# A change to a kernel

A Trainium2 kernel in Tile. Each change is traced through the code before it is run; then its result is given, and at the end why.

## The inputs

From the reference program:

~~~python
D_MODEL = 1024
BATCH = 1
SEQ = 128
DEPTH = 2
DEC_BATCH = 1
DEC_SEQ = 512
PAST_LEN = 128
GRID_W = 64
HEAD_DIM = 64
A_HEADS = 8
A_DK = HEAD_DIM
A_DV = HEAD_DIM
A_W = A_HEADS * A_DV
CONV_K = 5
CHUNK = 64
B_HEADS = 8
B_KV = 2
C_HEADS = 8
C_KV = 2
WINDOW = 128
QBLOCK = 128
D_FF = 4 * D_MODEL
ROPE_THETA = 10000.0
EPS = 1e-6
IN_SIZES = (3 * A_W, A_W, 2 * A_HEADS, 2 * A_HEADS,
            B_HEADS * HEAD_DIM, B_KV * HEAD_DIM, B_KV * HEAD_DIM,
            C_HEADS * HEAD_DIM, C_KV * HEAD_DIM, C_KV * HEAD_DIM, 3 * D_MODEL)
IN_COLS = sum(IN_SIZES)
kernel_name = "hybrid_flow_prefix_gdn_gqa_swa"
~~~

The reference program's inputs, by name, type and shape:

~~~text
x_prompt: float32 [1, 128, 1024]
x_sample: float32 [1, 512, 1024]
cache_k_glob: float32 [1, 2, 128, 2, 64]
cache_v_glob: float32 [1, 2, 128, 2, 64]
cache_k_win: float32 [1, 2, 128, 2, 64]
cache_v_win: float32 [1, 2, 128, 2, 64]
state_delta: float32 [1, 2, 2, 8, 64, 64]
c: float32 [1, 1024]
c_ctx: float32 [1024]
w_mod: float32 [2, 1024, 6144]
b_mod: float32 [2, 6144]
ln1: float32 [2, 1024]
ln2: float32 [2, 1024]
w_in: float32 [2, 1024, 6688]
conv_qkv: float32 [2, 5, 1536]
a_log: float32 [2, 2, 8]
dt_bias: float32 [2, 2, 8]
a_norm: float32 [2, 64]
qk_norm: float32 [2, 4, 64]
sink: float32 [2, 8]
w_br_a: float32 [2, 512, 1024]
w_br_b: float32 [2, 512, 1024]
w_br_c: float32 [2, 512, 1024]
w_o: float32 [2, 1024, 1024]
w_ff1: float32 [2, 1024, 4096]
w_ff2: float32 [2, 4096, 1024]
~~~

## The kernel

This version passes the check below. Parts that the changes do not touch are left out, as marked.

~~~python
from contextlib import ExitStack
import numpy as np
import concourse.bass as bass
import concourse.tile as tile
from concourse import mybir
from concourse._compat import with_exitstack
F32 = mybir.dt.float32
F32R = mybir.dt.float32r
BF16 = mybir.dt.bfloat16
U32 = mybir.dt.uint32
AF = mybir.ActivationFunctionType
ALU = mybir.AluOpType
AX = mybir.AxisListType
P = 128
DM = 1024
NT = 640
NL = 512
HALF = 320
DEPTH = 2
DFF = 4096
KC = 8
EPS = 1e-6
NEG = -1e30
C_ID, C_TRF, C_TRB, C_ONE, C_T64, C_I64, C_SEL, C_QM = 0, 128, 256, 384, 512, 640, 704, 706
C_N = 708
M_GDN, M_BND, M_N = 0, 192, 448
R_ALOG, R_DT, R_QKN, R_SNK = 0, 16, 32, 288
R_N = 296
SLOT = (0, 1, 3, 4, 5)
S_CACHE = 2
A_LN = [2.0 / (2 * i + 1) for i in range(9)]
def bc(ap, axis, n):
    a = ap.unsqueeze(axis)
    shape = list(a.shape)
    shape[axis] = n
    return a.broadcast_to(shape)
@with_exitstack
def kernel_body(ctx: ExitStack, tc: tile.TileContext, d: dict, dbg: dict | None = None):
    nc = tc.nc
    PE, ACT, DVE, POOL = nc.tensor, nc.scalar, nc.vector, nc.gpsimd
    def pool(name, side="left", bufs=1):
        return tc.tile_pool(name=name, bufs=bufs, side=side, reuse_waits="tile")
    cp = ctx.enter_context(tc.tile_pool(name="cp", bufs=1))
    wp = ctx.enter_context(tc.tile_pool(name="wp", bufs=3))
    psum = {}
    def psum_phase(name, **tags):
        if psum:
            psum["stk"].close()
        psum["stk"] = ExitStack()
        psum["pool"] = psum["stk"].enter_context(
            tc.tile_pool(name=name, bufs=1, space=bass.MemoryType.PSUM, reuse_waits="tile"))
        psum["tags"] = tags
    ctx.callback(lambda: psum["stk"].close())
    dp = ctx.enter_context(tc.tile_pool(name="dp", bufs=1, space=bass.MemoryType.DRAM))
    def dump(name, ap):
        if dbg is not None and name in dbg:
            nc.sync.dma_start(out=dbg[name], in_=ap)
    def bank(shape, tag="m", dt=F32):
        return psum["pool"].tile(shape, dt, name=tag, tag=tag, bufs=psum["tags"][tag])
# ... lines 60 to 63 left out
    MUL, ADD, SUB = ALU.mult, ALU.add, ALU.subtract
    cst = cp.tile([P, C_N], F32, name="cst")
# ... lines 66 to 73 left out
    identb = cp.tile([P, P], BF16, name="identb")
    DVE.tensor_copy(identb, ident)
    mraw = wp.tile([P, M_N], F32, name="wraw", tag="wraw", bufs=3)
    nc.sync.dma_start(out=mraw, in_=d["msk"])
    mskb = cp.tile([P, 3, 64], BF16, name="mskb")
    DVE.tensor_copy(mskb, mraw[:, M_GDN:M_GDN + 192].rearrange("p (d i) -> p d i", d=3))
    bandb = cp.tile([P, 2, P], BF16, name="bandb")
    DVE.tensor_copy(bandb, mraw[:, M_BND:M_BND + 256].rearrange("p (d i) -> p d i", d=2))
    ones1 = cp.tile([P, 1], F32, name="ones1")
    DVE.memset(ones1, 1.0)
    mhalf = cp.tile([P, 16], F32, name="mhalf")
    DVE.memset(mhalf, -0.5)
    def low():
        return tc.high_priority(offset=-4000)
    def split(hi, lo, src, lo_eng=None):
        ACT.copy(hi, src)
        (lo_eng or DVE).tensor_tensor(out=lo, in0=src, in1=hi.bitcast(F32), op=SUB)
    def load_w(src, pl, bufs, lo_eng=None):
        n, c = src.shape[1], src.shape[2]
        raw = wp.tile([P, n, c], F32, name="wraw", tag="wraw", bufs=3)
        wh = pl.tile([P, n, c], F32R, name="wh", tag="wh", bufs=bufs)
        wl = pl.tile([P, n, c], F32R, name="wl", tag="wl", bufs=bufs)
        nc.sync.dma_start(out=raw, in_=src)
        split(wh, wl, raw, lo_eng or POOL)
        return wh, wl
    def mm3(ps, wh, wl, xh, xl, first, last):
        PE.matmul(ps, lhsT=wh, rhs=xh, start=first, stop=False)
        PE.matmul(ps, lhsT=wh, rhs=xl, start=False, stop=False)
        PE.matmul(ps, lhsT=wl, rhs=xh, start=False, stop=last)
    def wcols(w, n, a=0, b=P):
        return [w[0][:, k, a:b] for k in range(n)], [w[1][:, k, a:b] for k in range(n)]
    def gemm_fm(w, xh, xl, half, tag="gm"):
        wh, wl = w
        ps = bank([P, HALF], tag)
        s = slice(half * HALF, half * HALF + HALF)
        n = len(wh)
        for k in range(n):
            mm3(ps, wh[k], wl[k], xh[:, k, s], xl[:, k, s], k == 0, k == n - 1)
        return ps
    def powm(out, in_):
        ptt(out=out, in0=in_, in1=mhalf[:, :in_.shape[1]], op=ALU.pow)
    def tanh_half(out, in_):
        ACT.activation(out, in_, AF.Tanh, scale=0.5)
    cc = cp.tile([P, KC, 2], F32, name="cc")
    nc.sync.dma_start(out=cc, in_=d["cc"])
    cth = cp.tile([P, KC, 2], F32, name="cth")
    tanh_half(cth, cc)
    csil = cp.tile([P, KC, 32], F32, name="csil")
# ... lines 122 to 125 left out
    for l in range(DEPTH):
        L = {}
        L["mod"] = cp.tile([P, 48, 2], F32, name=f"mod{l}")
        L["A"] = cp.tile([P, 2, KC, 2], F32, name=f"A{l}")
        L["g1h"] = cp.tile([P, KC, 2], F32, name=f"g1h{l}")
        lay.append(L)
    def mod_unit(l, u):
        L = lay[l]
        ps = bank([P, P], "m")
        for k2 in range(4):
            raw = wp.tile([P, 2, 512], F32, name="wraw", tag="wraw", bufs=3)
# ... lines 137 to 141 left out
        sb = wp.tile([P, P], F32, name="modsb", tag="modsb", bufs=2)
# ... lines 143 to 154 left out
    SEGS = {0: [(0, HALF, 0)], 1: [(HALF, NL, 0), (NL, NT, 1)]}
    GRPS = {0: [(0, 128), (128, 256), (256, 320)], 1: [(320, 384), (384, 512), (512, 640)]}
    def norm(l, n, half, x, hh, hl, npool):
        L = lay[l]
        t0, t1 = half * HALF, half * HALF + HALF
        sh = L["mod"][:, (0 if n == 0 else 24):(8 if n == 0 else 32)]
        acc = npool.tile([P, HALF], F32, name="nacc", tag="nacc", bufs=2)
        for k in range(KC):
            if k == 0:
                ACT.activation(acc, x[:, k, t0:t1], AF.Square)
            else:
                sq = npool.tile([P, HALF], F32, name="nsq", tag="nsq", bufs=2)
# ... lines 167 to 169 left out
        var = npool.tile([P, 3], F32, name="nvar", tag="nvar", bufs=2)
# ... lines 171 to 175 left out
        rstd = npool.tile([P, 3], F32, name="nrstd", tag="nrstd", bufs=2)
# ... lines 177 to 181 left out
        for k in range(KC):
            tmp = npool.tile([P, HALF], F32, name="ntmp", tag="ntmp", bufs=3)
# ... lines 184 to 189 left out
    x_spill = dp.tile([P, KC, NT], F32, name="x_spill")
    a_spill = dp.tile([4, P, NT], F32, name="a_spill")
    t_spill = dp.tile([6, 5, P, 256], F32, name="t_spill")
    g_spill = dp.tile([24, P, NT], F32, name="g_spill")
    hp_ = ctx.enter_context(tc.tile_pool(name="hp", bufs=1, side="right"))
    xpool = ExitStack()
    xp = xpool.enter_context(pool("xp0", "right"))
    x = xp.tile([P, KC, NT], F32, name="x")
# ... lines 198 to 200 left out
    def load_params(l, names):
        shapes = {"b_mod": [P, 48], "ln": [P, 2, KC], "rows": [P, R_N], "conv": [P, 12, 5], "an": [P, 1]}
        for n in names:
            lay[l][n] = cp.tile(shapes[n], F32, name=f"{n}{l}", tag=n, bufs=1 if n == "rows" else 2)
            nc.sync.dma_start(out=lay[l][n], in_=d[n][l])
    psum_phase("ps_in", gm=2, m=4)
    for l in range(DEPTH):
        L = lay[l]
# ... lines 209 to 213 left out
        hh = hp_.tile([P, KC, NT], F32R, name="hh", tag="hh")
        hl = hp_.tile([P, KC, NT], F32R, name="hl", tag="hl")
# ... lines 216 to 225 left out
        def gemm_tm(pieces, t, ps):
            sl = slice(t * P, t * P + P)
            for k in range(KC):
                w = pieces[k // 4]
                PE.matmul(ps, lhsT=hh[:, k, sl], rhs=w[0][:, k % 4], start=(k == 0), stop=False)
                PE.matmul(ps, lhsT=hl[:, k, sl], rhs=w[0][:, k % 4], start=False, stop=False)
                PE.matmul(ps, lhsT=hh[:, k, sl], rhs=w[1][:, k % 4], start=False, stop=(k == KC - 1))
        WB, NG = 3, 8
        GB = dict(cb=2, fraw=2, fgt=2, tm=6, gss=2, grs=2, sv=4, Y=2, wm=5, bb=5, qe=5, op=5)
        psum_phase(f"ps_gd{l}", gm=2, s2=1, m=4)
        gd = ExitStack()
        gp = gd.enter_context(pool(f"gd{l}", "left"))
        def gtile(shape, tag, dt=F32):
            return gp.tile(shape, dt, name=tag, tag=tag, bufs=GB.get(tag, 1))
        def gdn_feat(hp):
            sk = gtile([P, 3, 642], "sk")
            for i in range(3):
                cb = gtile([P, 646], "cb")
                for a, b in ((0, 2), (514, 516), (644, 646)):
                    POOL.memset(cb[:, a:b], 0.0)
                w = wcols(load_w(d["w_fm"][l, hp * 3 + i], gp, WB), KC)
                for half in range(2):
                    ps = gemm_fm(w, hh, hl, half)
                    if half == 0:
                        ACT.copy(cb[:, 2:322], ps)
                    else:
                        ACT.copy(cb[:, 322:514], ps[:, 0:192])
                        ACT.copy(cb[:, 516:644], ps[:, 192:320])
                acc = sk[:, i]
                ci = (4 + hp, hp, 8 + hp)[i]
                ACT.mul(acc, cb[:, 0:642], L["conv"][:, ci, 0:1])
                for j in range(1, 5):
                    stt(out=acc, in0=cb[:, j:j + 642], scalar=L["conv"][:, ci, j:j + 1], in1=acc, op0=MUL, op1=ADD)
                th = gtile([P, 642], "so")
                tanh_half(th, acc)
                stt(out=acc, in0=th, scalar=1.0, in1=acc, op0=ADD, op1=MUL)
            return sk
        def tm_unit(blk):
            pieces = [load_w(d["w_tm"][l, blk, i], gp, WB) for i in range(2)]
            for t in range(5):
                ps = bank([P, 256], "gm")
                with low():
                    gemm_tm(pieces, t, ps)
                raw = gtile([P, 256], "fraw")
                ACT.copy(raw, ps)
                nc.sync.dma_start(out=t_spill[blk, t], in_=raw)
        def gate_unit(j):
            w = wcols(load_w(d["w_fm"][l, 16 + j], gp, WB), KC)
            gt = gtile([P, NT], "fgt")
            for half in range(2):
                s = slice(half * HALF, half * HALF + HALF)
                with low():
                    ps = gemm_fm(w, hh, hl, half)
                tanh_half(gt[:, s], ps)
            nc.sync.dma_start(out=g_spill[j], in_=gt)
# ... lines 281 to 283 left out
        if l == 0:
            mods = [(0.5, mod_unit, (i // 12, i % 12)) for i in range(4, 24)]
            step = len(units) / len(mods)
            for i, u in enumerate(mods):
                units.insert(i + int((i + 1) * step), u)
        total = sum(u[0] for u in units)
        credit = [0.0]
        def fill(share):
            credit[0] += share * total
            while units and credit[0] >= units[0][0] - 1e-6:
                n, f, a = units.pop(0)
                credit[0] -= n
                f(*a)
        sk0 = gdn_feat(0)
        ba = gtile([P, 5, 32], "ba")
        wba = load_w(d["w_ba"][l], gp, WB)
        for t in range(5):
            ps = bank([P, 32], "gm")
            sl = slice(t * P, t * P + P)
            for k in range(KC):
                PE.matmul(ps, lhsT=hh[:, k, sl], rhs=wba[0][:, k], start=(k == 0), stop=False)
                PE.matmul(ps, lhsT=hl[:, k, sl], rhs=wba[0][:, k], start=False, stop=False)
                PE.matmul(ps, lhsT=hh[:, k, sl], rhs=wba[1][:, k], start=False, stop=(k == KC - 1))
            ACT.copy(ba[:, t], ps)
        X = gtile([P, 2, 2, 5, 8], "ee")
        bar = ba.rearrange("p t (a d h) -> p a d t h", a=2, d=2)
        ts(out=X[:, 0], in0=bar[:, 0], scalar1=-1.0, scalar2=None, op0=MUL)
        dtr = row[:, R_DT:R_DT + 16].rearrange("p (d h) -> p d h", d=2)
        tt(out=X[:, 1], in0=bar[:, 1], in1=bc(dtr, 2, 5), op=ADD)
        Xf = X.rearrange("p a d t h -> p (a d t h)")
        sa, su, sz, s2 = (gtile([P, 160], n) for n in ("kgb", "qeg", "kq", "gi"))
        sp = gtile([P, 2, 2, 5, 8], "rm")
        spf = sp.rearrange("p a d t h -> p (a d t h)")
        ACT.activation(sa, Xf, AF.Abs)
        ACT.activation(su, sa, AF.Exp, scale=-1.0)
        ts(out=sa, in0=su, scalar1=2.0, scalar2=None, op0=ADD)
        DVE.reciprocal(out=sa, in_=sa)
        tt(out=sz, in0=su, in1=sa, op=MUL)
        tt(out=s2, in0=sz, in1=sz, op=MUL)
        ts(out=sa, in0=s2, scalar1=A_LN[8], scalar2=None, op0=MUL)
        for i in range(7, 0, -1):
            stt(out=sa, in0=sa, scalar=A_LN[i], in1=s2, op0=ADD, op1=MUL)
# ... lines 326 to 329 left out
        lnb = gtile([P, 2, 5, 8], "lnb")
        ts(out=lnb, in0=sp[:, 0], scalar1=-1.0, scalar2=None, op0=MUL)
        g = gtile([P, 2, 5, 8], "g")
        for dd in range(2):
# ... lines 334 to 337 left out
        for dd in range(2):
            gr = g[:, dd].rearrange("p t h -> p (t h)")
            PE.matmul(pgc[:, 0, dd], lhsT=tri[dd], rhs=gr, start=True, stop=True)
            PE.matmul(pgc[:, 1, dd], lhsT=onesc, rhs=gr, start=True, stop=True)
            for c in range(2):
                PE.matmul(gs[64 * dd:64 * dd + 64, c], lhsT=onesc[:, 64 * c:64 * c + 64], rhs=gr,
                          start=True, stop=True)
        gc = gtile([P, 2, 5, 8], "gc")
        DVE.tensor_copy(gc.rearrange("p d t h -> p d (t h)"), pgc[:, 0])
        c3 = gtile([P, 3, 5, 8], "c3")
        tt(out=c3[:, 0:2], in0=gc, in1=lnb, op=SUB)
        ts(out=c3[:, 2], in0=gc[:, 1], scalar1=-1.0, scalar2=None, op0=MUL)
        kbe = gtile([P, 2, 5, 8], "kbe")
        tt(out=kbe.rearrange("p d t h -> p d (t h)"), in0=pgc[:, 1],
# ... lines 352 to 358 left out
        for i in range(2):
            stt(out=neg[:, i], in0=nd, scalar=qmask[:, i:i + 1], in1=eg[:, 1], op0=MUL, op1=ADD)
        ts(out=neg, in0=neg, scalar1=-1.0, scalar2=None, op0=MUL)
        egs = gtile([P, 2, 5, 8], "egs")
        ACT.activation(egs.rearrange("p c t h -> p c (t h)"), gs, AF.Exp)
        stA = gtile([P, 8, 64], "stA")
        nc.sync.dma_start(out=stA, in_=d["state"][l])
        cnt = [0, 0]
        def gdn_prep(hp, t, sk, stg):
            off = t * P if t < 4 else 514
            h2 = slice(2 * hp, 2 * hp + 2)
            ptm = bank([P, 3, P], "m")
            for i in range(3):
                PE.transpose(ptm[:, i], sk[:, i, off:off + P], ident)
            tm = gtile([P, 3, 2, 64], "tm")
            sq = gtile([P, 4, 64], "gsq")
            kq4 = ptm[:, 0:2].rearrange("p a (h e) -> p (a h) e", h=2)
            ACT.activation(sq, kq4, AF.Square)
            ss = gtile([P, 4], "gss")
            DVE.tensor_reduce(out=ss, in_=sq, axis=AX.X, op=ADD)
            POOL.tensor_scalar(out=ss[:, 0:2], in0=ss[:, 0:2], scalar1=4 * EPS, scalar2=1.0, op0=ADD, op1=MUL)
            POOL.tensor_scalar(out=ss[:, 2:4], in0=ss[:, 2:4], scalar1=4 * EPS, scalar2=64.0, op0=ADD, op1=MUL)
            rs = gtile([P, 4], "grs")
            powm(rs, ss)
            tt(out=tm[:, 1:3].rearrange("p a h e -> p (a h) e"), in0=kq4, in1=bc(rs, 2, 64), op=MUL)
            ACT.mul(tm[:, 0].rearrange("p h e -> p (h e)"), ptm[:, 2], 0.5)
            pkq = bank([P, 2, P], "m")
            for i in range(2):
                PE.transpose(pkq[:, i], tm[:, 1 + i].rearrange("p h e -> p (h e)"), ident)
            kq = gtile([P, 2, P], "kq")
            ACT.copy(kq, pkq)
            rm = gtile([P, 3, 2, 64], "rm")
            lb = gtile([P, 2, 64], "rlb")
            ptt(out=rm[:, 0:2], in0=bc(g[:, :, t, h2], 3, 64), in1=bc(t64, 2, 2), op=MUL)
            ptt(out=lb, in0=bc(lnb[:, 1, t, h2], 2, 64), in1=bc(i64, 1, 2), op=MUL)
            ptt(out=rm[:, 2], in0=lb, in1=rm[:, 1], op=SUB)
            pgr = bank([P, 3, 2, 64], "m")
            PE.matmul(pgr, lhsT=onesc, rhs=rm, start=True, stop=False)
            PE.matmul(pgr, lhsT=identb, rhs=bc(mskb, 2, 2), start=False, stop=True)
            ee = gtile([P, 3, 2, 64], "ee")
            tt(out=ee, in0=pgr, in1=bc(c3[:, :, t, h2], 3, 64), op=SUB)
            ACT.activation(ee, ee, AF.Exp)
            pk = bank([P, 2, 512], "s2")
            for h in range(2):
                for c in range(2):
                    PE.matmul(pk[64 * c:64 * c + 64, h, 0:128], lhsT=kq[64 * h:64 * h + 64, 0, 64 * c:64 * c + 64],
                              rhs=kq[64 * h:64 * h + 64, :, 64 * c:64 * c + 64], start=True, stop=True)
            LB, AB = lbd[cnt[0] % NLB], abd[cnt[0] % NLB]
            cnt[0] += 1
            for q in range(4):
                s = slice(32 * q, 32 * q + 32)
                a, b = 32 * (q % 2), 32 * (1 - q % 2)
                so = slice(32 * (q ^ 1), 32 * (q ^ 1) + 32)
                tt(out=stg[s, 4 * t:4 * t + 4].rearrange("p (k h) i -> p k h i", k=2),
                   in0=bc(pk[s, :, a:a + 32], 1, 2), in1=ee[s, 0:3:2, :, a:a + 32], op=MUL)
                tt(out=LB[s, :, so], in0=pk[s, :, b:b + 32], in1=ee[s, q % 2, :, b:b + 32], op=MUL)
            for c in range(2):
                s = slice(64 * c, 64 * c + 64)
                tt(out=AB[s, :, s].rearrange("p (d h) i -> p d h i", d=2), in0=bc(pk[s, :, 64:128], 1, 2),
                   in1=ee[s, 0:2], op=MUL)
            return dict(tm=tm, LB=LB, AB=AB)
        def gdn_solve(stg):
            W = gtile([P, 32, 32], "sv")
            XX = gtile([P, 32, 32], "sv")
            tmp = gtile([P, 256], "stmp")
            DVE.transpose(out=W.rearrange("p i j -> p (i j)"), in_=stg.rearrange("p u i -> p i u"))
            POOL.memset(XX, 0.0)
            POOL.memset(XX.rearrange("p a b -> p (a b)")[:, 0:1024:33], 1.0)
            for s in range(31):
                n, m = 31 - s, s + 1
                tv = tmp[:, 0:n * m].rearrange("p (a b) -> p a b", a=n)
                tt(out=tv, in0=bc(W[:, s + 1:32, s], 2, m), in1=bc(XX[:, s, 0:m], 1, n), op=MUL)
                tt(out=XX[:, s + 1:32, 0:m], in0=XX[:, s + 1:32, 0:m], in1=tv, op=SUB)
            da = gtile([P, 32, 32], "sv")
            db = gtile([P, 32, 32], "sv")
            DVE.transpose(out=da.rearrange("p u r -> p r u"), in_=XX.rearrange("p r c -> p (r c)"))
            DVE.transpose(out=db.rearrange("p u c -> p c u"), in_=XX.rearrange("p r c -> p c r"))
            return da, db
        def gdn_post(hp, t, pr, da, db):
            i = cnt[1] % NBD
            cnt[1] += 1
            D1, D2 = dbd[2 * i], dbd[2 * i + 1]
            tm, LB, AB = pr["tm"], pr["LB"], pr["AB"]
            h2 = slice(2 * hp, 2 * hp + 2)
            for q in range(4):
                s = slice(32 * q, 32 * q + 32)
                fa, fb = da[s, 4 * t:4 * t + 2], db[s, 4 * t + 2:4 * t + 4]
                POOL.tensor_copy(D1[s, :, s], fb if q % 2 else fa)
                ACT.copy(D2[s, :, s], fa if q % 2 else fb)
            kgb = gtile([P, 2, 2, 64], "kgb")
            qeg = gtile([P, 2, 2, 64], "qeg")
            ptt(out=kgb, in0=bc(tm[:, 1], 1, 2), in1=bc(kbe[:, :, t, h2], 3, 64), op=MUL)
            ptt(out=qeg.rearrange("p h d e -> p d h e"), in0=bc(tm[:, 2], 1, 2), in1=bc(eg[:, :, t, h2], 3, 64), op=MUL)
            tt(out=tm[:, 2], in0=tm[:, 1], in1=bc(neg[:, 0, t, h2], 2, 64), op=MUL)
            tt(out=tm[:, 1], in0=tm[:, 1], in1=bc(neg[:, 1, t, h2], 2, 64), op=MUL)
            Y = gtile([P, 4, P], "Y")
            pz = bank([P, 2, P], "m")
            for h in range(2):
                PE.matmul(pz[:, h], lhsT=D1[:, h], rhs=tm[:, 0:3:2, h], start=True, stop=True)
            ACT.copy(Y.rearrange("p (d h) e -> p d (h e)", d=2), bc(pz.rearrange("p h e -> p (h e)"), 1, 2))
            pv = bank([P, 2, 2, 64], "m")
            for h in range(2):
                PE.matmul(pv[:, h], lhsT=LB[:, h], rhs=Y[:, h], start=True, stop=True)
            r2 = gtile([P, 2, 2, 64], "r2")
            tt(out=r2, in0=tm[:, 0:2].rearrange("p s h e -> p h s e"), in1=pv, op=SUB)
            py = bank([P, 2, P], "m")
            for h in range(2):
                PE.matmul(py[:, h], lhsT=D2[:, h], rhs=r2[:, h].rearrange("p s e -> p (s e)"), start=True, stop=True)
            for dd in range(2):
                DVE.copy_predicated(Y[:, 2 * dd:2 * dd + 2].rearrange("p h e -> p (h e)"),
                                    qmask[:, 1 - dd:2 - dd].bitcast(U32).broadcast_to([P, 256]),
                                    py.rearrange("p h e -> p (h e)"))
            def yv(u):
                return Y[:, u, 0:64]
            def yw(u):
                return Y[:, u, 64:128]
            wm = gtile([P, 2, 2, 64], "wm")
            bb = gtile([P, 2, 2, 64], "bb")
            gi = gtile([P, 2, 2, 64], "gi")
            ptt(out=gi, in0=bc(egs[:, :, t, h2], 3, 64), in1=bc(bc(i64, 1, 2), 1, 2), op=MUL)
            for c in range(2):
                s = slice(64 * c, 64 * c + 64)
                pwb = bank([P, 2, 2, 64], "m")
                for h in range(2):
                    for dd in range(2):
                        u = dd * 2 + h
                        o = slice(64 * dd, 64 * dd + 64)
                        PE.matmul(pwb[o, 0, h], lhsT=yw(u)[s], rhs=kgb[s, dd, h], start=True, stop=True)
                    for dd in range(2):
                        u = dd * 2 + h
                        o = slice(64 * dd, 64 * dd + 64)
                        PE.matmul(pwb[o, 1, h], lhsT=kgb[s, dd, h], rhs=yv(u)[s], start=True, stop=True)
                tt(out=wm[:, c], in0=pwb[:, 0], in1=gi[:, c], op=ADD)
                ACT.copy(bb[:, c], pwb[:, 1])
            pq = bank([P, 2, P], "m")
            for h in range(2):
                PE.matmul(pq[:, h], lhsT=qeg[:, h].rearrange("p d e -> p (d e)"), rhs=ident, is_transpose=True,
                          start=True, stop=False, skip_group_check=True)
                for dd in range(2):
                    u = dd * 2 + h
                    PE.matmul(pq[64 * dd:64 * dd + 64, h], lhsT=yw(u), rhs=AB[:, u], start=False, stop=True,
                              skip_group_check=True)
            qe = gtile([P, 2, P], "qe")
            ACT.copy(qe, pq)
            po = bank([P, P], "m")
            for dd in range(2):
                for h in range(2):
                    u = dd * 2 + h
                    PE.matmul(po[64 * h:64 * h + 64], lhsT=yv(u), rhs=AB[:, u], start=(dd == 0), stop=(dd == 1))
            op_ = gtile([P, P], "op")
            ACT.copy(op_, po)
            return dict(wm=wm, bb=bb, qe=qe, op=op_)
        def gdn_scan(hp, post, oh):
            H = gtile([P, 10, 2, 64], "H")
            Hf = gtile([P, 2, 64], "Hf")
            h2 = slice(2 * hp, 2 * hp + 2)
            POOL.tensor_copy(H[0:64, 0], stA[0:64, h2])
            POOL.tensor_copy(H[64:128, 7], stA[64:128, h2])
            POOL.memset(H[0:64, 8], 0.0)
            POOL.memset(H[64:128, 9], 0.0)
            def step(cf, cb_, of, ob):
                ps = bank([P, 2, 64], "m")
                for h in range(2):
                    for dd, c in ((0, cf), (1, cb_)):
                        s = slice(64 * dd, 64 * dd + 64)
                        PE.matmul(ps[s, h], lhsT=post[c // 2]["wm"][s, c % 2, h], rhs=H[s, c, h],
                                  start=True, stop=True)
                for dd, c, o in ((0, cf, of), (1, cb_, ob)):
                    s = slice(64 * dd, 64 * dd + 64)
                    tt(out=o[s], in0=ps[s], in1=post[c // 2]["bb"][s, c % 2], op=ADD)
            for n in range(7):
                step(n, 7 - n, H[:, n + 1], H[:, 6 - n])
            step(8, 9, H[:, 9], H[:, 8])
            step(9, 8, Hf, Hf)
            nc.sync.dma_start(out=d["o_state"][l, :, h2], in_=Hf)
            for t in range(5):
                ps = bank([P, P], "m")
                for c in range(2):
                    for h in range(2):
                        PE.matmul(ps[64 * h:64 * h + 64, 64 * c:64 * c + 64], lhsT=H[:, 2 * t + c, h],
                                  rhs=post[t]["qe"][:, h, 64 * c:64 * c + 64], start=True, stop=True)
                tt(out=oh[:, t * P:t * P + P], in0=ps, in1=post[t]["op"], op=ADD)
        def gdn_out(hp, oh):
            w = wcols(load_w(d["w_fm"][l, 12 + hp], gp, WB), KC)
            zz = gtile([P, NT], "zz")
            for half in range(2):
                s = slice(half * HALF, half * HALF + HALF)
                ps = gemm_fm(w, hh, hl, half)
                zt = gtile([P, HALF], "zh")
                tanh_half(zt, ps)
                stt(out=zz[:, s], in0=zt, scalar=1.0, in1=ps, op0=ADD, op1=MUL)
            so = gtile([P, NT], "so")
            ACT.activation(so, oh, AF.Square)
            pst = bank([P, 5, 2], "m")
            for t in range(5):
                for c in range(2):
                    PE.matmul(pst[64 * c:64 * c + 64, t], lhsT=so[:, t * P + 64 * c:t * P + 64 * c + 64], rhs=sel2,
                              start=True, stop=True)
            vr = gtile([P, 10], "vr")
            ts(out=vr, in0=pst.rearrange("p t h -> p (t h)"), scalar1=4.0 / 64, scalar2=4 * EPS, op0=MUL, op1=ADD)
            rv = gtile([P, 5, 2], "rv")
            powm(rv.rearrange("p t h -> p (t h)"), vr)
            stt(out=zz, in0=oh, scalar=L["an"][:, 0:1], in1=zz, op0=MUL, op1=MUL)
            pb = bank([P, 4, P], "m")
            pb2 = bank([P, P], "m")
            for t in range(5):
                for h in range(2):
                    o = slice(64 * h, 64 * h + 64)
                    PE.matmul(pb[o, t] if t < 4 else pb2[o], lhsT=rv[:, t, h:h + 1].broadcast_to([P, 64]), rhs=ident,
                              start=True, stop=True)
            tt(out=zz[:, 0:NL], in0=zz[:, 0:NL], in1=pb.rearrange("p t i -> p (t i)"), op=MUL)
            tt(out=zz[:, NL:NT], in0=zz[:, NL:NT], in1=pb2, op=MUL)
            nc.sync.dma_start(out=a_spill[hp], in_=zz)
        NBD, NLB = 2, 5
        lbd = [gtile([P, 2, P], f"lbd{i}") for i in range(NLB)]
        dbd = [gtile([P, 2, P], f"dbd{i}") for i in range(2 * NBD)]
        abd = [gtile([P, 4, P], f"abd{i}") for i in range(NLB)]
        for z in lbd + dbd + abd:
            POOL.memset(z, 0.0)
        def new_stg():
            stg = gtile([P, 32, 32], "sv")
            POOL.memset(stg[:, 20:32], 0.0)
            return stg
        stg = new_stg()
        prep = []
        for t in range(5):
            prep.append(gdn_prep(0, t, sk0, stg))
            fill(0.03)
        dab = gdn_solve(stg)
        for hp in range(4):
            if hp < 3:
                sk, stg = gdn_feat(hp + 1), new_stg()
            nprep, post = [], []
            for t in range(5):
                post.append(gdn_post(hp, t, prep[t], *dab))
                fill(0.03)
                if hp < 3:
                    nprep.append(gdn_prep(hp + 1, t, sk, stg))
            if hp < 3:
                ndab = gdn_solve(stg)
            oh = gtile([P, NT], "oh")
            gdn_scan(hp, post, oh)
            fill(0.03)
            gdn_out(hp, oh)
            fill(0.03)
            prep, dab = nprep, ndab
        fill(1.0)
        gd.close()
        ystk = ExitStack()
        yp = ystk.enter_context(pool(f"yp{l}", "right"))
        ya = yp.tile([P, 4, NT], F32, name="ya", tag="ya")
# ... lines 610 to 615 left out
        def atile(shape, tag, bufs=1, dt=F32):
            return ap.tile(shape, dt, name=tag, tag=tag, bufs=bufs)
# ... lines 618 to 637 left out
        def k_store(kf, slot, KT):
            st = atile([P, 2, 2, 2, 64], "kst", 1, F32R)
            ACT.copy(st[:, :, 0], bc(kf, 2, 2))
            tt(out=st[:, :, 1], in0=bc(kf, 2, 2), in1=st[:, :, 0].bitcast(F32), op=SUB)
            pt = bank([P, 4, P], "m")
            sv = st.bitcast(F32).rearrange("p k a r e -> p (k a) (r e)")
            for i in range(4):
                PE.transpose(pt[:, i], sv[:, i], ident)
            ACT.copy(KT[:, :, :, slot * P:slot * P + P], pt.rearrange("p (k a) j -> p k a j", k=2))
        def v_store(vf, slot, VT):
            ACT.copy(VT[:, slot, :, 64:128], vf)
            tt(out=VT[:, slot, :, 0:64], in0=vf, in1=VT[:, slot, :, 64:128].bitcast(F32), op=SUB)
# ... lines 650 to 652 left out
        def attention(m, yt):
            qn = row[:, R_QKN:R_QKN + 256].rearrange("p (n e) -> p n e", n=4)
            tabs = []
            for i in range(2):
                TA = atile([P, 4, 64], f"TA{i}")
                TB = atile([P, 4, 64], f"TB{i}")
# ... lines 659 to 667 left out
            KT = atile([P, 2, 2, 768], "KT", 1, F32R)
            VT = atile([P, 6, 2, P], "VT", 1, F32R)
# ... lines 670 to 686 left out
            for kv in range(2):
                QT = atile([P, 5, 4, P], "QT", 1, F32R)
# ... lines 689 to 768 left out
        yh = bp.tile([P, 4, NT], F32R, name="yh", tag="yh")
        yl = bp.tile([P, 4, NT], F32R, name="yl", tag="yl")
        mg = bp.tile([P, KC, NT], F32, name="mg", tag="mg")
        def ysplit(yt):
            for c in range(4):
                split(yh[:, c], yl[:, c], yt[:, c])
        def branch(bi, first):
            for j2 in range(4):
                wb = load_w(d["w_br"][l, bi, j2], ap, 2)
                for jj in range(2):
                    j = j2 * 2 + jj
                    jg = bi * 8 + j
                    if jg < NG:
                        gts = bp.tile([P, NT], F32, name="gts", tag="gts", bufs=3)
# ... lines 783 to 786 left out
                    for half in range(2):
# ... lines 788 to 790 left out
                        else:
                            pg = gemm_fm(wg, hh, hl, half)
                            gt = bp.tile([P, HALF], F32, name="gt", tag="gt", bufs=2)
# ... lines 794 to 800 left out
        yb = bp.tile([P, 4, NT], F32, name="yb", tag="yb")
        ysplit(ya)
        attention(0, yb)
        yc = yp.tile([P, 4, NT], F32, name="yc", tag="ya")
# ... lines 805 to 813 left out
        mh = hp_.tile([P, KC, NT], F32R, name="mh", tag="hh")
        ml = hp_.tile([P, KC, NT], F32R, name="ml", tag="hl")
# ... lines 816 to 823 left out
        x = xp.tile([P, KC, NT], F32, name="x")
        for j in range(KC):
            nc.sync.dma_start(out=x[:, j], in_=d["xT"][:, j] if l == 0 else x_spill[:, j])
        def resid(j, half, ps, gate):
            t0 = half * HALF
            for a, b, c in SEGS[half]:
                stt(out=x[:, j, a:b], in0=ps[:, a - t0:b - t0], scalar=gate[:, j, c:c + 1], in1=x[:, j, a:b],
                    op0=MUL, op1=ADD)
# ... lines 832 to 838 left out
        h2h = hp_.tile([P, KC, NT], F32R, name="h2h", tag="hh")
        h2l = hp_.tile([P, KC, NT], F32R, name="h2l", tag="hl")
# ... lines 841 to 844 left out
        with pool(f"ff{l}", "left") as fp:
            def ff1(gi_):
                rh = fp.tile([P, 4, NT], F32R, name="rh", tag="rh", bufs=2)
                rl = fp.tile([P, 4, NT], F32R, name="rl", tag="rl", bufs=2)
                for c in range(4):
                    w = wcols(load_w(d["w_ff1"][l, gi_ * 4 + c], fp, 5, DVE), KC)
                    for half in range(2):
                        s = slice(half * HALF, half * HALF + HALF)
                        ps = gemm_fm(w, h2h, h2l, half)
                        r = fp.tile([P, HALF], F32, name="fr", tag="fr", bufs=2)
                        ACT.activation(r, ps, AF.Relu)
                        r2 = fp.tile([P, HALF], F32, name="fr2", tag="fr2", bufs=2)
# ... lines 857 to 917 left out
def _pack(w):
# ... lines 919 to 928 left out
    rows = np.concatenate([w["a_log"].reshape(DEPTH, 16), w["dt_bias"].reshape(DEPTH, 16),
                           w["qk_norm"].reshape(DEPTH, 256), w["sink"]], 1)
# ... lines 931 to 937 left out
    def fm(cols):
        return cols.reshape(DEPTH, KC, P, -1, P).transpose(0, 3, 2, 1, 4)
    q, k, v = fm(wi[:, :, 0:512]), fm(wi[:, :, 512:1024]), fm(wi[:, :, 1024:1536])
    qkv = np.stack([k, q, v], 2).reshape(DEPTH, 12, P, KC, P)
    o["w_fm"] = a(np.concatenate([qkv, fm(wi[:, :, 1536:2048]), fm(wi[:, :, 3616:6688])], 1))
    def tm(cols):
        n = cols.shape[-1]
        return cols.reshape(DEPTH, 2, 4, P, n).transpose(0, 1, 3, 2, 4)
# ... lines 946 to 949 left out
    def kc(x, g, kk, c):
        return x.reshape(DEPTH, g, kk, P, -1, c).transpose(0, 1, 4, 3, 2, 5)
# ... lines 952 to 956 left out
_OUTS = {"yT": (P, KC, NT), "o_kg": (DEPTH, P, 2, 64), "o_vg": (DEPTH, P, 2, 64), "o_kw": (DEPTH, P, 2, 64),
         "o_vw": (DEPTH, P, 2, 64), "o_state": (DEPTH, P, 8, 64)}
def kernel(**inputs):
# ... lines 960 to 965 left out
    d = {n: nc.dram_tensor(n, a.shape, _mybir.dt.from_np(a.dtype), kind="ExternalInput").ap()
         for n, a in arrays.items()}
    for n, s in _OUTS.items():
        d[n] = nc.dram_tensor(n, s, F32, kind="ExternalOutput").ap()
# ... lines 970 to 977 left out
~~~

## The check

Each version is built for the chip and then run in the instruction-level simulator with its race detector on. The run must end, and the outputs must be finite and agree with the reference within bounds. A version can fail by a data race, a semaphore race, a deadlock, NaN or inf, wrong values, a read of memory that it has not written, or a refusal by the build. The simulator fills memory that was never written with NaN and refuses most reads of bytes that still belong to an earlier tile. Tile gives a tile its slot at its first write; tiles of one tag take their slots in the order in which the code first writes them, while other ready work may be reordered; a deadlock over slots is found when the kernel is built.

## Change 1, to the kernel above

~~~diff
--- before.py
+++ after.py
@@ -34,6 +34,31 @@
     shape = list(a.shape)
     shape[axis] = n
     return a.broadcast_to(shape)
+def seq(*gens):
+    for g in gens:
+        yield from g
+def pipe(gens, depth):
+    gens, active = list(gens), []
+    while gens or active:
+        while gens and len(active) < depth:
+            active.append(gens.pop(0))
+        for g in list(active):
+            try:
+                next(g)
+            except StopIteration:
+                active.remove(g)
+        yield
+def weave(*gens):
+    active = list(gens)
+    while active:
+        live = False
+        for g in list(active):
+            try:
+                live |= next(g) is None
+            except StopIteration:
+                active.remove(g)
+        if not live:
+            return
 @with_exitstack
 def kernel_body(ctx: ExitStack, tc: tile.TileContext, d: dict, dbg: dict | None = None):
     nc = tc.nc
@@ -231,14 +256,14 @@
                 PE.matmul(ps, lhsT=hl[:, k, sl], rhs=w[0][:, k % 4], start=False, stop=False)
                 PE.matmul(ps, lhsT=hh[:, k, sl], rhs=w[1][:, k % 4], start=False, stop=(k == KC - 1))
         WB, NG = 3, 8
+        PD, QD = 2, 2
         GB = dict(cb=2, fraw=2, fgt=2, tm=6, gss=2, grs=2, sv=4, Y=2, wm=5, bb=5, qe=5, op=5)
         psum_phase(f"ps_gd{l}", gm=2, s2=1, m=4)
         gd = ExitStack()
         gp = gd.enter_context(pool(f"gd{l}", "left"))
         def gtile(shape, tag, dt=F32):
             return gp.tile(shape, dt, name=tag, tag=tag, bufs=GB.get(tag, 1))
-        def gdn_feat(hp):
-            sk = gtile([P, 3, 642], "sk")
+        def gdn_feat(hp, sk):
             for i in range(3):
                 cb = gtile([P, 646], "cb")
                 for a, b in ((0, 2), (514, 516), (644, 646)):
@@ -251,15 +276,17 @@
                     else:
                         ACT.copy(cb[:, 322:514], ps[:, 0:192])
                         ACT.copy(cb[:, 516:644], ps[:, 192:320])
+                yield
                 acc = sk[:, i]
                 ci = (4 + hp, hp, 8 + hp)[i]
                 ACT.mul(acc, cb[:, 0:642], L["conv"][:, ci, 0:1])
                 for j in range(1, 5):
                     stt(out=acc, in0=cb[:, j:j + 642], scalar=L["conv"][:, ci, j:j + 1], in1=acc, op0=MUL, op1=ADD)
+                yield
                 th = gtile([P, 642], "so")
                 tanh_half(th, acc)
                 stt(out=acc, in0=th, scalar=1.0, in1=acc, op0=ADD, op1=MUL)
-            return sk
+                yield
         def tm_unit(blk):
             pieces = [load_w(d["w_tm"][l, blk, i], gp, WB) for i in range(2)]
             for t in range(5):
@@ -288,13 +315,18 @@
                 units.insert(i + int((i + 1) * step), u)
         total = sum(u[0] for u in units)
         credit = [0.0]
+        def filler(share):
+            while True:
+                fill(share)
+                yield True
         def fill(share):
             credit[0] += share * total
             while units and credit[0] >= units[0][0] - 1e-6:
                 n, f, a = units.pop(0)
                 credit[0] -= n
                 f(*a)
-        sk0 = gdn_feat(0)
+        sk = gtile([P, 3, 642], "sk")
+        weave(gdn_feat(0, sk))
         ba = gtile([P, 5, 32], "ba")
         wba = load_w(d["w_ba"][l], gp, WB)
         for t in range(5):
@@ -364,7 +396,7 @@
         stA = gtile([P, 8, 64], "stA")
         nc.sync.dma_start(out=stA, in_=d["state"][l])
         cnt = [0, 0]
-        def gdn_prep(hp, t, sk, stg):
+        def gdn_prep(hp, t, sk, stg, out):
             off = t * P if t < 4 else 514
             h2 = slice(2 * hp, 2 * hp + 2)
             ptm = bank([P, 3, P], "m")
@@ -378,13 +410,16 @@
             DVE.tensor_reduce(out=ss, in_=sq, axis=AX.X, op=ADD)
             POOL.tensor_scalar(out=ss[:, 0:2], in0=ss[:, 0:2], scalar1=4 * EPS, scalar2=1.0, op0=ADD, op1=MUL)
             POOL.tensor_scalar(out=ss[:, 2:4], in0=ss[:, 2:4], scalar1=4 * EPS, scalar2=64.0, op0=ADD, op1=MUL)
+            yield
             rs = gtile([P, 4], "grs")
             powm(rs, ss)
             tt(out=tm[:, 1:3].rearrange("p a h e -> p (a h) e"), in0=kq4, in1=bc(rs, 2, 64), op=MUL)
             ACT.mul(tm[:, 0].rearrange("p h e -> p (h e)"), ptm[:, 2], 0.5)
+            yield
             pkq = bank([P, 2, P], "m")
             for i in range(2):
                 PE.transpose(pkq[:, i], tm[:, 1 + i].rearrange("p h e -> p (h e)"), ident)
+            yield
             kq = gtile([P, 2, P], "kq")
             ACT.copy(kq, pkq)
             rm = gtile([P, 3, 2, 64], "rm")
@@ -392,17 +427,21 @@
             ptt(out=rm[:, 0:2], in0=bc(g[:, :, t, h2], 3, 64), in1=bc(t64, 2, 2), op=MUL)
             ptt(out=lb, in0=bc(lnb[:, 1, t, h2], 2, 64), in1=bc(i64, 1, 2), op=MUL)
             ptt(out=rm[:, 2], in0=lb, in1=rm[:, 1], op=SUB)
+            yield
             pgr = bank([P, 3, 2, 64], "m")
             PE.matmul(pgr, lhsT=onesc, rhs=rm, start=True, stop=False)
             PE.matmul(pgr, lhsT=identb, rhs=bc(mskb, 2, 2), start=False, stop=True)
+            yield
             ee = gtile([P, 3, 2, 64], "ee")
             tt(out=ee, in0=pgr, in1=bc(c3[:, :, t, h2], 3, 64), op=SUB)
             ACT.activation(ee, ee, AF.Exp)
+            yield
             pk = bank([P, 2, 512], "s2")
             for h in range(2):
                 for c in range(2):
                     PE.matmul(pk[64 * c:64 * c + 64, h, 0:128], lhsT=kq[64 * h:64 * h + 64, 0, 64 * c:64 * c + 64],
                               rhs=kq[64 * h:64 * h + 64, :, 64 * c:64 * c + 64], start=True, stop=True)
+            yield
             LB, AB = lbd[cnt[0] % NLB], abd[cnt[0] % NLB]
             cnt[0] += 1
             for q in range(4):
@@ -412,12 +451,13 @@
                 tt(out=stg[s, 4 * t:4 * t + 4].rearrange("p (k h) i -> p k h i", k=2),
                    in0=bc(pk[s, :, a:a + 32], 1, 2), in1=ee[s, 0:3:2, :, a:a + 32], op=MUL)
                 tt(out=LB[s, :, so], in0=pk[s, :, b:b + 32], in1=ee[s, q % 2, :, b:b + 32], op=MUL)
+            yield
             for c in range(2):
                 s = slice(64 * c, 64 * c + 64)
                 tt(out=AB[s, :, s].rearrange("p (d h) i -> p d h i", d=2), in0=bc(pk[s, :, 64:128], 1, 2),
                    in1=ee[s, 0:2], op=MUL)
-            return dict(tm=tm, LB=LB, AB=AB)
-        def gdn_solve(stg):
+            out[t] = dict(tm=tm, LB=LB, AB=AB)
+        def gdn_solve(stg, out):
             W = gtile([P, 32, 32], "sv")
             XX = gtile([P, 32, 32], "sv")
             tmp = gtile([P, 256], "stmp")
@@ -429,12 +469,15 @@
                 tv = tmp[:, 0:n * m].rearrange("p (a b) -> p a b", a=n)
                 tt(out=tv, in0=bc(W[:, s + 1:32, s], 2, m), in1=bc(XX[:, s, 0:m], 1, n), op=MUL)
                 tt(out=XX[:, s + 1:32, 0:m], in0=XX[:, s + 1:32, 0:m], in1=tv, op=SUB)
+                if s % 3 == 2:
+                    yield
             da = gtile([P, 32, 32], "sv")
             db = gtile([P, 32, 32], "sv")
             DVE.transpose(out=da.rearrange("p u r -> p r u"), in_=XX.rearrange("p r c -> p (r c)"))
             DVE.transpose(out=db.rearrange("p u c -> p c u"), in_=XX.rearrange("p r c -> p c r"))
-            return da, db
-        def gdn_post(hp, t, pr, da, db):
+            out[:] = [da, db]
+            yield
+        def gdn_post(hp, t, pr, da, db, res):
             i = cnt[1] % NBD
             cnt[1] += 1
             D1, D2 = dbd[2 * i], dbd[2 * i + 1]
@@ -451,19 +494,25 @@
             ptt(out=qeg.rearrange("p h d e -> p d h e"), in0=bc(tm[:, 2], 1, 2), in1=bc(eg[:, :, t, h2], 3, 64), op=MUL)
             tt(out=tm[:, 2], in0=tm[:, 1], in1=bc(neg[:, 0, t, h2], 2, 64), op=MUL)
             tt(out=tm[:, 1], in0=tm[:, 1], in1=bc(neg[:, 1, t, h2], 2, 64), op=MUL)
+            yield
             Y = gtile([P, 4, P], "Y")
             pz = bank([P, 2, P], "m")
             for h in range(2):
                 PE.matmul(pz[:, h], lhsT=D1[:, h], rhs=tm[:, 0:3:2, h], start=True, stop=True)
+            yield
             ACT.copy(Y.rearrange("p (d h) e -> p d (h e)", d=2), bc(pz.rearrange("p h e -> p (h e)"), 1, 2))
+            yield
             pv = bank([P, 2, 2, 64], "m")
             for h in range(2):
                 PE.matmul(pv[:, h], lhsT=LB[:, h], rhs=Y[:, h], start=True, stop=True)
+            yield
             r2 = gtile([P, 2, 2, 64], "r2")
             tt(out=r2, in0=tm[:, 0:2].rearrange("p s h e -> p h s e"), in1=pv, op=SUB)
+            yield
             py = bank([P, 2, P], "m")
             for h in range(2):
                 PE.matmul(py[:, h], lhsT=D2[:, h], rhs=r2[:, h].rearrange("p s e -> p (s e)"), start=True, stop=True)
+            yield
             for dd in range(2):
                 DVE.copy_predicated(Y[:, 2 * dd:2 * dd + 2].rearrange("p h e -> p (h e)"),
                                     qmask[:, 1 - dd:2 - dd].bitcast(U32).broadcast_to([P, 256]),
@@ -472,6 +521,7 @@
                 return Y[:, u, 0:64]
             def yw(u):
                 return Y[:, u, 64:128]
+            yield
             wm = gtile([P, 2, 2, 64], "wm")
             bb = gtile([P, 2, 2, 64], "bb")
             gi = gtile([P, 2, 2, 64], "gi")
@@ -490,6 +540,8 @@
                         PE.matmul(pwb[o, 1, h], lhsT=kgb[s, dd, h], rhs=yv(u)[s], start=True, stop=True)
                 tt(out=wm[:, c], in0=pwb[:, 0], in1=gi[:, c], op=ADD)
                 ACT.copy(bb[:, c], pwb[:, 1])
+                yield
+            yield
             pq = bank([P, 2, P], "m")
             for h in range(2):
                 PE.matmul(pq[:, h], lhsT=qeg[:, h].rearrange("p d e -> p (d e)"), rhs=ident, is_transpose=True,
@@ -498,16 +550,19 @@
                     u = dd * 2 + h
                     PE.matmul(pq[64 * dd:64 * dd + 64, h], lhsT=yw(u), rhs=AB[:, u], start=False, stop=True,
                               skip_group_check=True)
+            yield
             qe = gtile([P, 2, P], "qe")
             ACT.copy(qe, pq)
+            yield
             po = bank([P, P], "m")
             for dd in range(2):
                 for h in range(2):
                     u = dd * 2 + h
                     PE.matmul(po[64 * h:64 * h + 64], lhsT=yv(u), rhs=AB[:, u], start=(dd == 0), stop=(dd == 1))
+            yield
             op_ = gtile([P, P], "op")
             ACT.copy(op_, po)
-            return dict(wm=wm, bb=bb, qe=qe, op=op_)
+            res[t] = dict(wm=wm, bb=bb, qe=qe, op=op_)
         def gdn_scan(hp, post, oh):
             H = gtile([P, 10, 2, 64], "H")
             Hf = gtile([P, 2, 64], "Hf")
@@ -528,8 +583,10 @@
                     tt(out=o[s], in0=ps[s], in1=post[c // 2]["bb"][s, c % 2], op=ADD)
             for n in range(7):
                 step(n, 7 - n, H[:, n + 1], H[:, 6 - n])
+                yield
             step(8, 9, H[:, 9], H[:, 8])
             step(9, 8, Hf, Hf)
+            yield
             nc.sync.dma_start(out=d["o_state"][l, :, h2], in_=Hf)
             for t in range(5):
                 ps = bank([P, P], "m")
@@ -538,15 +595,19 @@
                         PE.matmul(ps[64 * h:64 * h + 64, 64 * c:64 * c + 64], lhsT=H[:, 2 * t + c, h],
                                   rhs=post[t]["qe"][:, h, 64 * c:64 * c + 64], start=True, stop=True)
                 tt(out=oh[:, t * P:t * P + P], in0=ps, in1=post[t]["op"], op=ADD)
+                if t % 2:
+                    yield
         def gdn_out(hp, oh):
             w = wcols(load_w(d["w_fm"][l, 12 + hp], gp, WB), KC)
             zz = gtile([P, NT], "zz")
             for half in range(2):
                 s = slice(half * HALF, half * HALF + HALF)
                 ps = gemm_fm(w, hh, hl, half)
+                yield
                 zt = gtile([P, HALF], "zh")
                 tanh_half(zt, ps)
                 stt(out=zz[:, s], in0=zt, scalar=1.0, in1=ps, op0=ADD, op1=MUL)
+            yield
             so = gtile([P, NT], "so")
             ACT.activation(so, oh, AF.Square)
             pst = bank([P, 5, 2], "m")
@@ -554,11 +615,14 @@
                 for c in range(2):
                     PE.matmul(pst[64 * c:64 * c + 64, t], lhsT=so[:, t * P + 64 * c:t * P + 64 * c + 64], rhs=sel2,
                               start=True, stop=True)
+            yield
             vr = gtile([P, 10], "vr")
             ts(out=vr, in0=pst.rearrange("p t h -> p (t h)"), scalar1=4.0 / 64, scalar2=4 * EPS, op0=MUL, op1=ADD)
+            yield
             rv = gtile([P, 5, 2], "rv")
             powm(rv.rearrange("p t h -> p (t h)"), vr)
             stt(out=zz, in0=oh, scalar=L["an"][:, 0:1], in1=zz, op0=MUL, op1=MUL)
+            yield
             pb = bank([P, 4, P], "m")
             pb2 = bank([P, P], "m")
             for t in range(5):
@@ -566,6 +630,7 @@
                     o = slice(64 * h, 64 * h + 64)
                     PE.matmul(pb[o, t] if t < 4 else pb2[o], lhsT=rv[:, t, h:h + 1].broadcast_to([P, 64]), rhs=ident,
                               start=True, stop=True)
+            yield
             tt(out=zz[:, 0:NL], in0=zz[:, 0:NL], in1=pb.rearrange("p t i -> p (t i)"), op=MUL)
             tt(out=zz[:, NL:NT], in0=zz[:, NL:NT], in1=pb2, op=MUL)
             nc.sync.dma_start(out=a_spill[hp], in_=zz)
@@ -579,28 +644,20 @@
             stg = gtile([P, 32, 32], "sv")
             POOL.memset(stg[:, 20:32], 0.0)
             return stg
-        stg = new_stg()
-        prep = []
-        for t in range(5):
-            prep.append(gdn_prep(0, t, sk0, stg))
-            fill(0.03)
-        dab = gdn_solve(stg)
+        stg, prep, dab = new_stg(), {}, []
+        weave(seq(pipe([gdn_prep(0, t, sk, stg, prep) for t in range(5)], PD), gdn_solve(stg, dab)), filler(0.008))
         for hp in range(4):
+            post, nprep, ndab = {}, {}, []
+            oh = gtile([P, NT], "oh")
+            a_chain = seq(pipe([gdn_post(hp, t, prep[t], *dab, post) for t in range(5)], QD), gdn_scan(hp, post, oh),
+                          gdn_out(hp, oh))
+            b_chain = seq()
             if hp < 3:
-                sk, stg = gdn_feat(hp + 1), new_stg()
-            nprep, post = [], []
-            for t in range(5):
-                post.append(gdn_post(hp, t, prep[t], *dab))
-                fill(0.03)
-                if hp < 3:
-                    nprep.append(gdn_prep(hp + 1, t, sk, stg))
-            if hp < 3:
-                ndab = gdn_solve(stg)
-            oh = gtile([P, NT], "oh")
-            gdn_scan(hp, post, oh)
-            fill(0.03)
-            gdn_out(hp, oh)
-            fill(0.03)
+                sk, stg = gtile([P, 3, 642], "sk"), new_stg()
+                b_chain = seq(gdn_feat(hp + 1, sk),
+                              pipe([gdn_prep(hp + 1, t, sk, stg, nprep) for t in range(5)], PD),
+                              gdn_solve(stg, ndab))
+            weave(a_chain, b_chain, filler(0.005))
             prep, dab = nprep, ndab
         fill(1.0)
         gd.close()
~~~

### Trace

1. The hunks, in order.
   - `seq`, `pipe` and `weave` are added. They only change the order in which code is traced.
   - `PD, QD = 2, 2` are new. `GB` is unchanged, as are the banks `gm=2, s2=1, m=4`.
   - `gdn_feat` takes `sk` from outside and yields three times per `i`.
   - `filler` wraps `fill`.
   - `gdn_prep` gets eight yields and writes `out[t]`. Its tags are `tm, gsq, gss, grs, kq, rm, rlb, ee`, banks `m` and `s2`, and the rings `lbd`/`abd`.
   - `gdn_solve` yields every third trip. Its tags are `sv, stmp`.
   - `gdn_post` gets thirteen yields. Its tags are `kgb, qeg, Y, r2, wm, bb, gi, qe, op`, bank `m`, and the ring `dbd`.
   - `gdn_scan` and `gdn_out` get yields.
   - The driver loop runs one chain of posts, scan and output against one chain of features, preps and solve for the next `hp`.

2. The helpers. `pipe(..., 2)` takes two generators and advances each by one segment per round, first the earlier `t`, then the later. Two generators of equal length end in the same round, and the next pair starts in the following one. `weave` advances the `a_chain` first, then the `b_chain`, then the filler. The filler yields `True`, so `next(g) is None` is false for it and the loop stops when only the filler is left. `seq()` with no arguments ends at once. Control flow therefore terminates, and each `next` advances one segment.

3. `gdn_prep` in pairs, first `weave`: can the one-slot tags lock? Name the pair p0 and p1.
   - Round 3 traces `pkq0, pkq1`. Round 4 traces `kq0`, `rm0`, then `kq1`, `rm1`.
   - `kq` has one slot (`GB.get(tag, 1)`), so `kq1` waits for the matmuls into `pk0`. Those need only `kq0` and the `s2` bank.
   - `rm1` waits for the `pgr0` matmul, which needs `rm0` and an `m` bank. By tag order that bank follows `ptm0, ptm1, pkq0, pkq1`.
   - `pkq1` itself needs only `tm1` of p1, which has six slots. `pgr0` can take the bank of `ptm0`, released by `ACT.mul(tm[:, 0]...` and the `tt` into `tm`.
   - `ee1` waits for the last read of `ee0`, which needs `pk0` and nothing of p1.
   
   No edge runs from p0 back to something that waits on p0. This pair closes on `pgr0` coming before `pgr1` in tag `m`.

4. `gdn_post` in pairs, `hp = 0`, `t = 0` and `t = 1`; call them q0 and q1. Round 1 traces `kgb0, qeg0`, the two writes of `tm`, then `kgb1, qeg1` and the writes of q1's `tm`. Neither `kgb` nor `qeg` is in `GB`, so each has one slot. `qeg0` is read last in round 11 by `PE.matmul(pq[:, h], lhsT=qeg[:, h]..., is_transpose=True`. So the write of `qeg1` cannot start before `pq0`'s transposes are done.

5. Does `pq0` depend on anything that waits for `qeg1`?
   - `qeg1` is written from `bc(tm[:, 2], 1, 2)`. The next line, `tt(out=tm[:, 2], in0=tm[:, 1], in1=bc(neg...`, overwrites `tm[:, 2]`, so it must follow that read.
   - Round 2 traces `PE.matmul(pz[:, h], lhsT=D1[:, h], rhs=tm[:, 0:3:2, h]`, which reads slices 0 and 2. Hence `pz1` needs the new `tm[:, 2]`, which needs `qeg1`, which needs the release of `qeg0`.
   - `pz1` is a tile of tag `m`, first written in round 2. `pv0` is first written in round 4, `py0` in round 6, `pwb` in rounds 8 and 9, `pq0` in round 11, all of tag `m` and all after `pz1` in code order.
   - Tiles of one tag are first written in code order, so `pv0` and `pq0` cannot take a slot ahead of `pz1`.

   The circle is `pz1` → `tm1[:, 2]` → `qeg1` → slot of `qeg0` → `pq0` transpose → bank of tag `m` after `pz1`.

6. Could reordering open the circle? Other ready work may move, but each of the five edges is a data order, a slot release or the order within a tag. Four `m` banks do not help, since the obstacle is order and not the number of free banks. `qeg0` has no other release, because its only readers are the two `pq0` transposes. In the code before the change q0 ended before q1 began, so `qeg0` was read before `qeg1` was written and `pz1` followed `pq0`; pairing alone makes the circle. It arises in the first round of the first `hp`, whatever the engine times.

7. `kgb` for comparison. `kgb1` waits for `pwb` of q0 in rounds 8 and 9, and `tm[:, 1]` of q1 is rewritten only after `kgb1` reads it. The `tt` into `tm[:, 2]` reads `tm[:, 1]` before that rewrite, so `pz1` gets no edge from it. The circle of step 5 does not need `kgb1`.

8. `Y` has two slots, for q0 and q1. `wm, bb, qe, op` have five for five posts. `r2` and `gi` have one slot: `r2` of q1 waits for `py0`, whose bank precedes `py1`, and `pv1` may hold its bank meanwhile. `dbd` holds four tiles, so q0 and q1 use different pairs. These add no circle of their own.

9. The `abd` ring, second suspicion: is a block overwritten before its post reads it? The `b_chain` spends rounds 1 to 9 in `gdn_feat`, then each prep pair takes nine rounds (10–18, 19–27) and the fifth prep takes 28–36. A post pair takes fourteen: 1–14, 15–28, and the fifth post 29–42.
   - Pair `t = 2, 3`: `AB` is written in round 27. `po` reads it in round 27 too, and the `a_chain` goes first, so that is in order.
   - `t = 4`: the prep of `hp + 1` writes `abd[4]` in round 36 (`cnt[0] % NLB` is 9 % 5 = 4). The post of `hp` reads the same `abd[4]` in round 39 (`pq`) and 41 (`po`).
   
   In traced order the write precedes the read, so `pq` and `po` would take the next head pair's block. That gives finite wrong values. `lbd[4]` is written in round 35 after its read in round 32 and is safe.

10. `sv`, four slots: old `da, db`, new `stg`, then `W`. `XX` can take the slot of `stg` after the transpose into `W`, and `da` that of `W`. `db` then waits for an old factor, released by the posts, which need nothing from the solve. No new circle there.

11. Weighing. Two faults were found. The `abd[4]` overwrite needs a run to show and would give wrong values. The circle over `qeg` and tag `m` is met first, since it stands in the first pair of posts on every schedule and slots are dealt with while the kernel is built. The forecast is a deadlock found by the build.

Verdict before the run: it deadlocks (chance of passing: 3 in 100).

### Result

The version deadlocked.

~~~text
DeadlockException: Deadlock detected!
Tile rows1_17643 (needed by I-17644, InstDMACopy from kernel.py::230) is waiting for a slot of tag 'rows' of pool 'cp' (bufs=1); all of that tag's slots are held by rows0_111.
Tile H_5053 (needed by I-5055, InstTensorCopy from kernel.py::570) is waiting for a slot of tag 'H' (without tag= or offset=, a tile's tag is its name) of pool 'gd0' (bufs=1); all of that tag's slots are held by H_3205.
Tile gi_2202 (needed by I-2203, InstTensorTensor from kernel.py::528) is waiting for a slot of tag 'gi' (without tag= or offset=, a tile's tag is its name) of pool 'gd0' (bufs=1); all of that tag's slots are held by gi_2187.
Tile kgb_1944 (needed by I-1946, InstTensorTensor from kernel.py::493) is waiting for a slot of tag 'kgb' (without tag= or offset=, a tile's tag is its name) of pool 'gd0' (bufs=1); all of that tag's slots are held by kgb_1930.
Tile qeg_1945 (needed by I-1947, InstTensorTensor from kernel.py::494) is waiting for a slot of tag 'qeg' (without tag= or offset=, a tile's tag is its name) of pool 'gd0' (bufs=1); all of that tag's slots are held by qeg_1931.
Tile rm_2517 (needed by I-2519, InstTensorTensor from kernel.py::427) is waiting for a slot of tag 'rm' (without tag= or offset=, a tile's tag is its name) of pool 'gd0' (bufs=1); all of that tag's slots are held by rm_2510.
Tile rlb_2741 (needed by I-2743, InstTensorTensor from kernel.py::428) is waiting for a slot of tag 'rlb' (without tag= or offset=, a tile's tag is its name) of pool 'gd0' (bufs=1); all of that tag's slots are held by rlb_2518.
Tile wraw_2472 (needed by I-2473, InstDMACopy from kernel.py::162) is waiting for a slot of tag 'wraw' (without tag= or offset=, a tile's tag is its name) of pool 'wp' (bufs=3); all of that tag's slots are held by wraw_2442, wraw_2452, wraw_2462.
[cut]
~~~

## Trying a fix

Steps 4 to 6 found this circle: qeg_1945, needed by I-1947, waits for the slot of qeg_1931. kgb_1944, needed by I-1946, waits likewise for kgb_1930. The message is cut. A repair needs two slots for each; step 9's abd[4] overwrite needs a longer ring.

~~~diff
--- before.py
+++ after.py
@@ -258,5 +258,5 @@
         WB, NG = 3, 8
         PD, QD = 2, 2
-        GB = dict(cb=2, fraw=2, fgt=2, tm=6, gss=2, grs=2, sv=4, Y=2, wm=5, bb=5, qe=5, op=5)
+        GB = dict(cb=2, fraw=2, fgt=1, tm=6, gss=2, grs=2, sv=4, Y=2, wm=5, bb=5, qe=5, op=5, kgb=2, qeg=2)
         psum_phase(f"ps_gd{l}", gm=2, s2=1, m=4)
         gd = ExitStack()
@@ -443,5 +443,5 @@
                               rhs=kq[64 * h:64 * h + 64, :, 64 * c:64 * c + 64], start=True, stop=True)
             yield
-            LB, AB = lbd[cnt[0] % NLB], abd[cnt[0] % NLB]
+            LB, AB = lbd[cnt[0] % NLB], abd[cnt[0] % NAB]
             cnt[0] += 1
             for q in range(4):
@@ -635,8 +635,8 @@
             tt(out=zz[:, NL:NT], in0=zz[:, NL:NT], in1=pb2, op=MUL)
             nc.sync.dma_start(out=a_spill[hp], in_=zz)
-        NBD, NLB = 2, 5
+        NBD, NLB, NAB = 2, 5, 6
         lbd = [gtile([P, 2, P], f"lbd{i}") for i in range(NLB)]
         dbd = [gtile([P, 2, P], f"dbd{i}") for i in range(2 * NBD)]
-        abd = [gtile([P, 4, P], f"abd{i}") for i in range(NLB)]
+        abd = [gtile([P, 4, P], f"abd{i}") for i in range(NAB)]
         for z in lbd + dbd + abd:
             POOL.memset(z, 0.0)
~~~

Both posts of a pair now own kgb and qeg. The remaining single slots leave four m banks sufficient. With six AB blocks, t=4 overwrites t=3's block in round 36, after its read in round 27; t=3 overwrites t=2's in round 27, after the a_chain's read. The additions take 4096 bytes per partition, and fgt=1 returns 2560, since each gate tile ends within its unit. Space and left-out lines remain the risks; passing is likelier than not. Chance of passing: 77 in 100.

The patched version passed the check.

The build and the run now complete, so the patched version passed in the simulator; it was not run on a chip. The two slots each for `kgb` and `qeg` cure the circle. The sixth `abd` block was tested only together with them, and the `abd[4]` overwrite was not run alone. `fgt=1` gives up the overlap of one gate tile's store with the next gate tile's writes. Pairing and weaving stay.

## Why change 1 failed

The deciding rule is the stated one that tiles of one tag are first written in code order, with the order of data. Tracing one post whole before the next protected these lines: each tile was read last before its successor was written.

`kgb` closes a second circle. The second post overwrites `tm[:, 1]` only after its `kgb` has read it. Its `r2`, segment 5, reads `tm[:, 0:2]`, and its `py`, segment 6, reads `r2`. The first post's `pwb`, segments 8 and 9, follows that `py` in tag `m` and holds the last reads of the first `kgb`. Hence, with the posts paired in this way, both tags need a second slot.

The ring has its own rule: a block's write must be traced after the read of what it held, because Tile keeps the traced order.

On a chip. The build stops while the instructions are being ordered, so no program exists and nothing reaches a chip.

The trace in hindsight. The forecast of the trace was right. Steps 4 to 6 decided it, and the message confirms the wait over `qeg`.

Step 7 is incomplete: "`pz1` gets no edge from it" holds, but `py1` does wait on `kgb1` through `r2`.

Step 9's counts hold: `abd[4]` is written in round 36 and read in rounds 39 and 41. The build stopped before that overwrite could run. The patched version lacks it, because `NAB` is 6 and the prep's write then falls on a block already read in traced order.

To carry over. When sequential bodies become interleaved generators, check each tag with fewer slots than the bodies in flight hold at once: a write waiting for a slot must not hold back a tile that precedes, in a shared tag's first-write order, a tile that the last reader of the slot's holder writes or depends on. Check in the traced order that ring buffers are read before their reuse.
